# A change to a kernel

A Trainium2 kernel in raw Bass. Each change is traced through the code before it is run; then its result is given, and at the end why.

## The inputs

From the reference program:

~~~python
D_MODEL = 2048
BATCH = 1
SEQ = 512
DEPTH = 1
DEC_BATCH = 8
DEC_SEQ = 8
PAST_LEN = 4096
PAGE_SIZE = 128
N_META = 16
MIX_WIDTH = D_MODEL
GDN_HEAD_DIM = 128
GDN_HEADS = (MIX_WIDTH // 2) // GDN_HEAD_DIM
GDN_KEY_W = GDN_HEADS * GDN_HEAD_DIM
GDN_VAL_W = GDN_HEADS * GDN_HEAD_DIM
HG_HEAD_DIM = 128
HG_EXPAND = 128
HG_HEADS = (MIX_WIDTH - GDN_VAL_W) // HG_HEAD_DIM
HG_KEY_W = HG_HEADS * HG_EXPAND
HG_VAL_W = HG_HEADS * HG_HEAD_DIM
CONV_W = 4
CHUNK = 64
D_FF = 4 * D_MODEL
EPS = 1e-6
SPLIT_SIZES = (GDN_KEY_W, GDN_KEY_W, GDN_VAL_W, GDN_VAL_W, GDN_HEADS, GDN_HEADS,
               HG_KEY_W, HG_KEY_W, HG_VAL_W, HG_VAL_W)
N_IN = 2 * GDN_KEY_W + 2 * GDN_VAL_W + 2 * GDN_HEADS + 2 * HG_KEY_W + 2 * HG_VAL_W
kernel_name = "hymba_gdn_hgrn2_decoder_step"
_drawn_inputs = setup_inputs
def setup_inputs(seed: int = 0) -> dict:
    key = jax.random.key(seed)
    ks = jax.random.split(key, 20)
    f32 = jnp.float32
    nrm = lambda k, shape, s: jax.random.normal(k, shape, f32) * s
    dt = jnp.exp(jax.random.uniform(ks[9], (DEPTH, GDN_HEADS), f32)
                 * (math.log(0.1) - math.log(0.001)) + math.log(0.001))
    return {
        "x_prompt": nrm(ks[0], (BATCH, SEQ, D_MODEL), 1.0),
        "x_sample": nrm(ks[1], (DEC_BATCH, DEC_SEQ, D_MODEL), 1.0),
        "state_gdn_conv": nrm(ks[2], (DEPTH, DEC_BATCH, CONV_W - 1, 3 * GDN_KEY_W), 1.0),
        "state_gdn": nrm(ks[3], (DEPTH, DEC_BATCH, GDN_HEADS, GDN_HEAD_DIM, GDN_HEAD_DIM), 0.1),
        "state_hgrn": nrm(ks[4], (DEPTH, DEC_BATCH, HG_HEADS, HG_EXPAND, HG_HEAD_DIM), 0.5),
        "meta_tokens": nrm(ks[5], (N_META, D_MODEL), 1.0),
        "norm1_w": 1.0 + nrm(ks[6], (DEPTH, D_MODEL), 0.02),
        "w_in": nrm(ks[7], (DEPTH, D_MODEL, N_IN), D_MODEL ** -0.5),
        "conv_w": nrm(ks[8], (DEPTH, CONV_W, 3 * GDN_KEY_W), 0.5),
        "a_log": jnp.log(jax.random.uniform(ks[10], (DEPTH, GDN_HEADS), f32, 1.0, 16.0)),
        "dt_bias": dt + jnp.log(-jnp.expm1(-dt)),
        "gdn_norm_w": 1.0 + nrm(ks[11], (DEPTH, GDN_HEAD_DIM), 0.02),
        "hgrn_lb": nrm(ks[12], (DEPTH, HG_KEY_W), 0.1),
        "hgrn_norm_w": 1.0 + nrm(ks[13], (DEPTH, HG_HEAD_DIM), 0.02),
        "w_out": nrm(ks[14], (DEPTH, MIX_WIDTH, D_MODEL), MIX_WIDTH ** -0.5),
        "norm2_w": 1.0 + nrm(ks[15], (DEPTH, D_MODEL), 0.02),
        "w_up": nrm(ks[16], (DEPTH, D_MODEL, D_FF), D_MODEL ** -0.5),
        "w_down": nrm(ks[17], (DEPTH, D_FF, D_MODEL), D_FF ** -0.5),
        "final_norm_w": 1.0 + nrm(ks[18], (D_MODEL,), 0.02),
    }
def setup_inputs(seed=0):
    import zlib
    import numpy as np
    out = dict(_drawn_inputs(seed))
    spreads = {}
    factors = {'gdn_norm_w': 6.81, 'hgrn_norm_w': 6.804, 'norm2_w': 3.26, 'final_norm_w': 2.834}
    for name, (base, spread) in spreads.items():
        noise = np.random.default_rng([zlib.crc32(name.encode()), seed]).standard_normal(out[name].shape)
        drawn = base * np.exp(spread * noise) if base else spread * noise
        out[name] = __import__('jax').numpy.asarray(drawn.astype(out[name].dtype))
    for name, factor in factors.items():
        out[name] = (out[name] * factor).astype(out[name].dtype)
    return out
~~~

## The kernel

This version passes the check below. Parts that the changes do not touch are left out, as marked.

~~~python
from contextlib import ExitStack
import concourse.bass as bass
from concourse import mybir
F32 = mybir.dt.float32
F32R = mybir.dt.float32r
U8 = mybir.dt.uint8
ALU = mybir.AluOpType
ACT = mybir.ActivationFunctionType
AX = mybir.AxisListType
P = 128
D = 2048
KT = D // P
SB, ST = 8, 8
NS, NM, NP_ = SB * ST, 16, 512
T0 = NS + NM
N = T0 + NP_
HALF = N // 2
NW = 5
HEADS = 8
N_IN = 8208
DFF = 4 * D
# ... lines 22 to 24 left out
PRE = TAPS - 1
# ... lines 26 to 35 left out
TH = TN // 2
KP = KT // 2
FORMS = 7
UP_PAIRS = DFF // P // 2
CHUNKS = UP_PAIRS // KP
PAIRS = UP_PAIRS + CHUNKS * KP
BLOCKS = 6
# ... lines 43 to 45 left out
MLP_U0 = OUT_U0 + 2 * KT
# ... lines 47 to 69 stand in the diff
def form_no(name):
    return F_ORDER.index(name) + 1
# ... lines 72 to 79 left out
def unit_order(h, i):
    return {13: 14, 14: 13}.get(i, i) if h == HEADS - 1 else i
# ... lines 82 to 97 stand in the diff
    return T0 if c == 0 else P
FIRSTS = [(0, NS + 1, ST), (T0, N, 64)]
# ... lines 100 to 106 stand in the diff
    if i or not isinstance(h, int) or h:
        eng.wait_ge(steps.sem, h * steps.n + i)
    steps.done(eng.tensor_tensor(spare[:, 0:1], spare[:, 1:2], spare[:, 1:2], ALU.add), name)
class Steps:
    def __init__(self, sem, names):
        self.sem, self.names, self.n = sem, list(names), len(names)
        self.next = 0
        assert len(set(self.names)) == self.n
    def done(self, ins, name):
        assert self.names[self.next % self.n] == name, (self.names[self.next % self.n], name)
        self.next += 1
        ins.then_inc(self.sem, 1)
    def wait(self, eng, name, h):
        eng.wait_ge(self.sem, h * self.n + (self.names.index(name) + 1))
def spread(stages, first, last):
    n = len(stages)
# ... lines 123 to 131 stand in the diff
             **spread([f"l{b}" for b in LEVELS] + ["o", "out", "st0"], 24, 58)}
START_PE = ["turn0", "turn1", "conv_rows", "vec_rows"] + [f"turn{k}" for k in range(2, KT)] + ["rstd", "cols"]
# ... lines 134 to 146 stand in the diff
GDN_POOL = [f"x{b}" for b in INV]
HG_PE = ["turn_v", "turn_k", "stw", "diag"] + [f"l{b}" for b in LEVELS] + ["o0", "o", "out", "st0"]
# ... lines 149 to 155 left out
def hymba_kernel(nc, io):
    ctx = ExitStack()
    with ctx:
        def sb(name, shape, dt=F32, stack=ctx):
            return stack.enter_context(nc.sbuf_tensor(name, shape, dt))
        def sem(name):
            return ctx.enter_context(nc.semaphore(name))
# ... lines 163 to 178 left out
        ones = sb("ones", [P, P])
# ... lines 180 to 193 left out
        diag = x_tok[:, 0, 0:NW * P].rearrange("p (a b) -> p a b", a=NW)
# ... lines 195 to 235 left out
        qkv = at(3, N)
        rs = at(2, N)
        aT, qkd, xl, tm, tT = (at(NW, P) for _ in range(5))
        pc = at(NW, 64)
        vbt = at(4, P)
        kdt = at(NW, P)
        r0T, r, vn = at(P), at(P), at(P)
        vn0 = r0T
        sc = at(2, P)
        decay = tm
# ... lines 246 to 248 left out
        eb, qe = (conv_f[:, i * N:i * N + N] for i in range(1, 3))
        qe_keb = tmp[:, 2 * N:2 * N + 2 * 3 * CW].rearrange("p (a n) -> p a n", a=2)
        kb, vb, keb = (gate_f[:, i * N:i * N + N] for i in range(3))
        vx = gate_f[:, 0:(SB + 1) * P].rearrange("p (a b) -> p a b", a=SB + 1)
        beta_row, b_row = (t.rearrange("p a b -> p (a b)")[:, 0:N] for t in (kdt, tT))
        go = qkv[:, 0, :]
        top[0] = 3 * CW
        hl, hb, hk = (at(N) for _ in range(3))
        hvx = at(SB + 1, P)
        heb, hkd, h_arg, hkk, hqe = (at(N) for _ in range(5))
# ... lines 259 to 271 left out
                t2 = sb("t2", [P, TH], stack=s2)
# ... lines 273 to 283 left out
                stage = sb("stage", [P, FORMS + 1, TH], stack=s2)
# ... lines 285 to 293 left out
        def form(i):
            f = forms_a[:, i] if i < 3 else forms_b[:, i - 3]
            return f[:, 0], f[:, 1]
        def wblock(n):
            r = BLOCK_AT[n % BLOCKS]
            return w_raw[:, r] if r < RAW else w_raw2[:, r - RAW]
# ... lines 300 to 302 left out
        main = [ctx.enter_context(nc.psum_tensor(f"main{i}", [P, 2, 512], F32)) for i in range(2)]
        mx = ctx.enter_context(nc.psum_tensor("mx", [P, 4, 512], F32))
        mxf = mx[:, :, :].rearrange("p b n -> p (b n)")
# ... lines 306 to 309 left out
        def pbank(p, name):
            b = 1 - p % 2
            return {"a": main[b][:, 0, 0:TH], "b": main[b][:, 1, 0:TH], "c": mx[:, b, 0:TH]}[name]
# ... lines 313 to 318 left out
        def sum_slot(p, n):
            return first_sums[:, n - 1] if p == 0 and n < 3 else w_sum[:, 0 if n == 1 else 1]
# ... lines 321 to 326 left out
        s_hi = sem("weights_hi")
        s_lo = sem("weights_lo")
        s_unit = sem("unit_done")
# ... lines 330 to 337 left out
        s_gst = sem("gdn_state_loaded")
# ... lines 339 to 355 left out
        s_v = [sem(f"block_loaded{i}") for i in range(BLOCKS)]
        s_ws = sem("weight_sum_made")
        s_fhi = sem("form_hi")
        s_flo = sem("form_lo")
        s_fraw = [sem(f"form_loaded{i}") for i in range(FORMS)]
# ... lines 361 to 380 left out
        gpe, gact, gdve, gpool = (Steps(sem("gdn_pe"), GDN_PE), Steps(sem("gdn_act"), GDN_ACT),
                                  Steps(sem("gdn_dve"), GDN_DVE), Steps(sem("gdn_pool"), GDN_POOL))
# ... lines 383 to 397 left out
        def _(sp):
# ... lines 399 to 472 left out
            for i, (k0, k1) in enumerate(((4, 5), (5, KP))):
                for j in range(2):
                    rows = slice(2 * k0 + j, 2 * k1 + j - 1, 2)
                    sp.dma_start(x1_half(j, 0)[:, k0:k1, 0:NS], xT_dram[:, rows, 0:NS]).then_inc(s_xT[i], 16)
                    sp.dma_start(x1_half(j, 0)[:, k0:k1, NS:TH], xT_dram[:, rows, T0:NM + TH]).then_inc(s_xT[i], 16)
                    sp.dma_start(x1_half(j, 1)[:, k0:k1, :], xT_dram[:, rows, NM + TH:N]).then_inc(s_xT[i], 16)
                    if i or j:
                        out_load(v)
                        v += 1
# ... lines 482 to 498 stand in the diff
                    m = 2 * ((p - UP_PAIRS) % KP) + j // 2
                    q, i = window(p)[0], 0
                    while i < KP:
                        n_ = min(KP - i, UP_PAIRS - q)
                        src = w_down[:, 2 * q + j % 2:2 * (q + n_ - 1) + j % 2 + 1:2, m * P:m * P + P]
                        sp.dma_start(wblock(n)[:, i:i + n_, :], src).then_inc(s_v[n % BLOCKS], 16)
                        q, i = 0, i + n_
                    return
                sp.dma_start(wblock(n), src).then_inc(s_v[n % BLOCKS], 16)
            def load_form(i):
                sp.wait_ge(s_unit, unit_of(UP_PAIRS - 1, i) + 1)
                sp.wait_ge(s_ust[0], 16 * (KP // 2))
                sp.wait_ge(s_ust[1], 16 * (KP // 2))
                sp.dma_start(form(i)[1].bitcast(F32), u_dram[0:KP, UB[i]].rearrange("k p n -> p k n")).then_inc(s_fraw[i], 16)
            def load_z(p):
                d = p - UP_PAIRS
                if d < 2:
                    sp.wait_ge(s_ust[0], 16 * (UP_PAIRS // 2))
                    sp.wait_ge(s_x1st[0], 16 * KP)
                    sp.wait_ge(s_x1st[1], 16 * KP)
# ... lines 519 to 533 stand in the diff
            sp.dma_start(xfin[:, :, :, :], x1_dram[0:KP - 1].rearrange("k p a n -> p k a n")).then_inc(s_xfin, 16)
            yp = io["y_prompt"][0].rearrange("(c p) d -> c p d", p=P)
            ys = io["y_sample"].rearrange("b t d -> (b t) d")
            for c in range(NW):
                rows = NS if c == 0 else P
# ... lines 539 to 545 left out
        def _(pool):
# ... lines 547 to 587 left out
            for i, b in enumerate(LEVELS):
                right = masks[:, i, :].rearrange("p (n t b) -> p n t b", t=2, b=b)[:, :, 1, :]
# ... lines 590 to 734 left out
        def win(ap, c, n=P):
            return ap[:, w0(c):w0(c) + n]
# ... lines 737 to 751 left out
        def bank(i, a, n, rows=P):
            return mx[0:rows, i, a:a + n]
        def wins(i, n=NW, w=P):
            return mxf[:, 512 * i:512 * i + n * w].rearrange("p (c t) -> p c t", c=n)
# ... lines 756 to 760 left out
        def _(pe):
            mm = pe.matmul
# ... lines 763 to 796 left out
            def start_k(k):
                if k % UK == 0:
                    pe.wait_ge(s_lo, k // UK + 1)
                pe.wait_ge(s_k_hi, k + 1)
                pe.wait_ge(s_k_lo, k + 1)
                ins = ktile(mains(0), k // UK, k % UK, k, k == 0, k == KT - 1)
# ... lines 803 to 815 stand in the diff
            def spread_rstd():
                cdve.wait(pe, "diag", 0)
# ... lines 818 to 835 left out
            def turns(i, src, cs):
                for n_, c in enumerate(cs):
                    ins = pe.transpose(mxf[:, 512 * i + n_ * P:512 * i + n_ * P + P], src(c), ident[:, :])
                return ins
            def t_levels(b):
                return range(NW) if b <= 8 else range(1, NW)
            def gdn(stage, h, first):
# ... lines 843 to 851 left out
                elif stage == "norms":
# ... lines 853 to 857 left out
                    gpe.done(token_sums(2, rs[:, 1, :]), "norms")
# ... lines 859 to 868 stand in the diff
                    W(gdve, "at")
# ... lines 870 to 884 stand in the diff
                elif stage[0] == "p" and stage != "p64":
# ... lines 886 to 897 left out
                elif stage[:2] == "tp" and stage != "tp64":
                    b = int(stage[2:])
# ... lines 900 to 906 stand in the diff
                elif stage[0] == "t" and stage[1:].isdigit():
# ... lines 908 to 1019 left out
            def conv_in(h, first):
# ... lines 1021 to 1023 left out
                n_ = 3 * SB * PRE
# ... lines 1025 to 1052 left out
            def out_step(q, v, k, first, last_, unit_end):
                if q in (0, EARLY):
                    pe.wait_ge(s_k_lo, KT + K_ORDER.index(k) + 1)
                u_ = OUT_U0 + v
# ... lines 1057 to 1069 left out
            for st in HG_STAGES:
                hg(st, HEADS - 1, None)
                while filled < FILL_TO.get(st, 0):
                    out_tile(*next(early))
# ... lines 1074 to 1079 stand in the diff
                out = pbank(p, "abacaba"[i])
                t = p - UP_PAIRS
                for k in ks:
                    if t > 0 and k == KP - 1 and i in (0, 3):
                        pe.wait_ge(s_flo, step_forms(t, i // 3))
                    if p == 0 and i < 3:
                        pe.wait_ge(s_flo, form_no(f"{i}_{k}"))
                    kx = k if t < 0 else window(p)[k] % KP
                    for n, (w, x) in enumerate(((hi_slot(u_), f_hi), (hi_slot(u_), f_lo), (w_lo[:, u_ % 2], f_hi))):
                        ins = mm(out, w[:, k, :], x[:, kx, :], start=i in (0, 1, 3) and k == 0 and n == 0,
                                 stop=k == KP - 1 and n == 2, skip_group_check=True)
# ... lines 1091 to 1097 stand in the diff
                        if p:
# ... lines 1099 to 1104 left out
                if i == 3 and p == 0:
                    pe.wait_ge(s_ws, 2)
                if i == 4:
# ... lines 1108 to 1115 stand in the diff
            part_product(0, 0, range(KP - 1))
# ... lines 1117 to 1124 left out
            for p in range(PAIRS):
# ... lines 1126 to 1132 stand in the diff
                             skip_group_check=True)
                return ins
            def turn_tiles(c, m0, m1):
                n_ = NS if c == 0 else P
                for m in range(m0, m1):
# ... lines 1138 to 1140 left out
                    rows = xfin[:, m // 2, 2 * j:2 * j + 2, :] if m < KT - 2 else z[:, (PAIRS - 1) % 2, 2 * j:2 * j + 2, :]
# ... lines 1142 to 1162 left out
        def _(act):
# ... lines 1164 to 1419 left out
            def form_hi(name):
                i, k = int(name[0]), name[1:]
                f_hi = form(i)[0]
# ... lines 1423 to 1461 left out
            def mlp_hi(p, i):
                u_ = unit_of(p, i)
# ... lines 1464 to 1476 stand in the diff
            def copy_product(p, n):
                i, dst = ((0, 0), (1, 3), (2, 1))[n]
                act.wait_ge(s_unit, unit_of(p, i) + 1)
                if p == 0 and n == 0:
                    act.wait_ge(s_flo, form_no("3a"))
# ... lines 1482 to 1496 left out
            def z_finish(p, r):
# ... lines 1498 to 1501 left out
                rows = z[:, p % 2, 2 * r:2 * r + 2, :]
                A(two(zsq[:, r, :]), rows, ACT.Square).then_inc(s_zq, 1)
                act.wait_ge(s_zq, 2 * e + r + 1)
                A(rows, rows, ACT.Copy, scale=final_w[:, 2 * e + r:2 * e + r + 1]).then_inc(s_zf, 1)
# ... lines 1506 to 1518 stand in the diff
                    if t == 2:
                        act.wait_ge(s_ust[1], 16 * (UP_PAIRS // 2))
                    else:
                        act.wait_ge(s_flo, step_forms(t - 1, group))
                act.dma_start(dst, src).then_inc(s_step[group], 16)
            def step_hi(t, group):
                q = (t + KP - 1) % KP
                i0, i1 = (4, 8) if group else (0, 3)
                f = forms_b if group else forms_a
                act.wait_ge(s_step[group], 16 * t)
                act.wait_ge(s_unit, unit_of(UP_PAIRS + t - 1, 6 if group else 2) + 1)
                A(f[:, :, 0, q, :], f[:, :, 1, q, :].bitcast(F32) if t == 1 else stage[:, i0:i1, :], ACT.Copy).then_inc(s_fhi, 1)
            def slot(p, i):
# ... lines 1532 to 1559 stand in the diff
                    if i == 0:
# ... lines 1561 to 1568 left out
            mlp_hi(0, 0)
# ... lines 1570 to 1580 stand in the diff
            form_hi("4b")
            act.wait_ge(s_n2, 1)
            A(two(rstd), main[0][:, :, 0:TH], ACT.Ln, bias=eps[:, :], scale=1.0 / D).then_inc(s_n2l, 1)
# ... lines 1584 to 1603 left out
            for c in range(NW):
                rows = NS if c == 0 else P
# ... lines 1606 to 1610 left out
        def _(dve):
# ... lines 1612 to 1657 left out
            def end_arg(out, b, rows=P):
                for o, v in ((seq(out), seq(b)), (out[:, NS:T0].unsqueeze(1), b[:, NS:T0].unsqueeze(1)),
                             (prompt(out), prompt(b))):
                    n_, t = v.shape[1], v.shape[2]
                    ins = TT(o, v[:, :, t - 1:t].to_broadcast([rows, n_, t]), v, ALU.subtract)
                return ins
# ... lines 1664 to 1729 left out
            def gdn(stage, h, first):
# ... lines 1731 to 1767 left out
                elif stage == "scores":
# ... lines 1769 to 1775 stand in the diff
                    done(TT(tT, ident[:, :].unsqueeze(1).to_broadcast([P, NW, P]), tT, ALU.subtract), "tt1")
                    W(gdve, "tt1")
                    done(turned(tm, tT, 0), "tr1")
# ... lines 1779 to 1789 stand in the diff
                    W(gpe, stage)
                    c0 = 0 if b <= 8 else 1
# ... lines 1792 to 1859 left out
            def take_level(i, h):
# ... lines 1861 to 1868 left out
                c0 = 0 if b < 8 else 1
# ... lines 1870 to 1873 left out
                right = ha[:, c0:, :].rearrange("p c (n t b) -> p (c n) t b", t=2, b=b)[:, :, 1, :]
# ... lines 1875 to 1877 left out
            def hg(stage, h, nxt):
# ... lines 1879 to 1883 left out
                elif stage == "gates":
# ... lines 1885 to 1894 left out
                    W(hdve, "k0")
# ... lines 1896 to 1904 stand in the diff
                    level_arg(0, h)
# ... lines 1906 to 1918 left out
                    done(dve.tensor_copy(hkdt, wins(2)), "kdt")
# ... lines 1920 to 2064 left out
            def form_lo(name):
                i, k = int(name[0]), name[1:]
                f_hi, f_lo = form(i)
                f_hi = f_hi.bitcast(F32)
                src = {0: x1_half(0, 0), 1: x1_half(0, 0), 3: x1_half(1, 0), 4: x1_half(0, 1), 5: x1_half(1, 1),
                       6: x1_half(0, 0)}.get(i)
                dve.wait_ge(s_fhi, form_no(name))
                if i < 3:
                    k = int(k[1:])
                    ins = TT(f_lo[:, k, :], t2[:, :] if i == 2 else src[:, k, :], f_hi[:, k, :], ALU.subtract)
                elif k == "a":
                    ins = TT(f_lo[:, 0:KP - 1, :], src[:, 0:KP - 1, :], f_hi[:, 0:KP - 1, :], ALU.subtract)
                elif name == "4b":
                    ins = TT(f_lo[:, KP - 1, :], src[:, KP - 1, :], f_hi[:, KP - 1, :], ALU.subtract)
                elif k == "b":
                    ins = STT(f_lo[:, KP - 1, :], src[:, KP - 1, :], norm2_w[:, KT - 1:KT], f_hi[:, KP - 1, :], ALU.mult,
                              ALU.subtract)
                else:
                    ins = TT(f_lo, src, f_hi, ALU.subtract)
                ins.then_inc(s_flo, 1)
# ... lines 2085 to 2102 left out
            for v in range(EARLY, 2 * KT):
# ... lines 2104 to 2108 left out
                for m in range(KT):
# ... lines 2110 to 2117 left out
                                token_form(k, n)
# ... lines 2119 to 2127 stand in the diff
                    if p == 1:
# ... lines 2129 to 2141 stand in the diff
                    ins = TT(a21, a11, a21, ALU.subtract)
# ... lines 2143 to 2149 stand in the diff
                        dve.wait_ge(s_sqs, KT)
                    ins = TT(sum_slot(p, 3), a12, sum_slot(p, 2), ALU.subtract)
# ... lines 2152 to 2161 stand in the diff
                if p >= UP_PAIRS:
                    o = z[:, p % 2]
                    dve.wait_ge(s_unit, unit_of(p, i) + 1)
                    if i == 0:
                        dve.wait_ge(s_zin[p % 2], 16 * ((p - UP_PAIRS) // 2 + 1))
# ... lines 2167 to 2192 left out
            def u_forms(p, n):
                g = ub[:, p % 2]
                if n == 0:
                    dve.wait_ge(s_sqr, 2 * p + 2)
                    TT(g[:, 1:6:4, :], g[:, 3:7:3, :], g[:, 0:4:3, :], ALU.subtract).then_inc(s_uf, 1)
                else:
                    dve.wait_ge(s_uf, 3 * p + 1)
                    TT(g[:, 2, :], g[:, 6, :], g[:, 1, :], ALU.subtract).then_inc(s_uf, 1)
                    dve.wait_ge(s_uf, 3 * p + 2)
# ... lines 2202 to 2209 stand in the diff
            def step_lo(t, group):
                q = (t + KP - 1) % KP
                f = forms_b if group else forms_a
                dve.wait_ge(s_fhi, step_forms(t, group))
# ... lines 2214 to 2250 stand in the diff
            token_form(KP - 1, 1)
# ... lines 2252 to 2255 left out
            form_lo("1_7")
# ... lines 2257 to 2274 stand in the diff
            for p in range(1, PAIRS):
# ... lines 2276 to 2281 left out
            for c in range(NW):
                rows = NS if c == 0 else P
# ... lines 2284 to 2309 left out
~~~

## The check

Each version is built for the chip and then run in the instruction-level simulator with its race detector on. The run must end, and the outputs must be finite and agree with the reference within bounds. A version can fail by a data race, a semaphore race, a deadlock, NaN or inf, wrong values, a read of memory that it has not written, or a refusal by the build. The simulator fills memory that was never written with NaN and refuses most reads of bytes that still belong to an earlier tile. The race detector takes semaphore waits and drains, with what follows from them, as order. Queue order serves between TensorE's matmuls and transposes, except in the row-tile case below; on another engine it does not order a compute instruction's write after an earlier compute instruction's read, whatever the distance. It also counts as data races, when nothing orders them, two engines on one PSUM bank and 32-partition quadrant, reads included; two matmuls from different row tiles of one tiling mode into one bank and quadrant; and two Pool instructions in which different Q7 cores both read or both write the same 16 partitions, the cores being counted from each operand's start partition. A wait on an engine's compute instruction covers its earlier compute instructions. Most reads of SBUF or PSUM bytes last written under another tensor's name are refused, padding included.

## Change 1, to the kernel above

~~~diff
--- before.py
+++ after.py
@@ -47,23 +47,22 @@
 K_ORDER = list(range(KT))
 MIX_GROUPS = [(0, 4), (4, 7), (8, 12), (12, 15)]
 UB = [0, 1, 2, 4, 5, 6, 7]
-BLOCK_AT = [0, 1, 2, 3, 4, 5]
-FIRST_BLOCKS = [2, 3, 0, 1]
+BLOCK_AT = [2, 3, 0, 1, 4, 5]
 PLANE = KP * N
 SPLITS_HI = {"gates": (7,), "l2": (8,), "l4": (9,), "l8": (10,), "l16": (11,), "l32": (12,), "l64": (13,), "o": (14,), "out": (15,)}
 SPLITS_LO = {"l4": (8,), "l8": (9,), "l16": (10,), "l32": (11,), "l64": (12,), "o": (13, 14), "out": (15,)}
 EARLY = 8
 EARLY_HI = {"diag": 1, "l2": 2, "l8": 3, "l32": 4, "l64": 5, "o": 6}
 EARLY_LO = {"gates_b": 0, "diag": 1, "l2": 2, "l8": 3, "l32": 4, "l64": 5, "o": 6}
-FILL_TO = {"gates": 7, "turn_v": 15, "turn_k": 19, "diag": 21, "l1": 24, "l2": 29, "l4": 34, "l8": 39, "l16": 45, "l32": 51,
+FILL_TO = {"gates": 7, "turn_v": 15, "turn_k": 19, "diag": 21, "l1": 26, "l2": 30, "l4": 34, "l8": 39, "l16": 45, "l32": 51,
            "l64": 56, "o": 60, "out": 64, "st0": 71}
-OUT_STEPS = ([(q, k) for q in range(2) for k in range(KP - 1)] + [(q, KP - 1) for q in range(2)]
+OUT_STEPS = ([(0, k) for k in range(KP - 1)] + [(1, k) for k in range(5)] + [(0, KP - 1)] + [(1, k) for k in range(5, KP)]
              + [(q, k) for q in range(2, EARLY) for k in range(KP)]
              + [(q, k) for q in range(EARLY, 2 * EARLY) for k in range(KP, KT)]
              + [(q, k) for q in range(2 * EARLY, EARLY + KT) for k in range(KT)])
 PART_AT = [(0, 288), (11520, 288), (576, 288), (1152, 288), (10592, 288), (12200, 288), (12776, 288), (11168, 2184)]
 F_ORDER = ([f"{i}_{k}" for k in range(KP - 1) for i in range(3)]
-           + ["0_7", "3a", "1_7", "5a", "4a", "3b", "2_7", "4b", "5b", "6"])
+           + ["0_7", "3a", "1_7", "5a", "3b", "2_7", "4a", "4b", "5b", "6"])
 VEC_ROWS = 3 * KT + HEADS + 2
 def unit_of(p, i):
     return MLP_U0 + FORMS * p + i
@@ -82,16 +81,22 @@
 def out_done(q):
     return OUT_U0 + last_unit(q) + 1
 STEPS = PAIRS - UP_PAIRS
-FIRST_FORMS = len(F_ORDER) + FORMS
+CHUNK_ORDER = ["c0", "c1", "c2", "c3", "s0", "c4", "c5", "s1", "c6"]
 def window(p):
     return [(p - UP_PAIRS + i) % UP_PAIRS for i in range(KP)]
+def block_of(p, quadrant):
+    return 4 * p + (quadrant + 2) % 4
 def block_loads(n):
     p = n // 4
     return 2 if p >= UP_PAIRS and p - UP_PAIRS + KP > UP_PAIRS else 1
 def block_count(n):
     return 16 * sum(block_loads(m) for m in range(n % BLOCKS, n + 1, BLOCKS))
+def chunk_no(name):
+    return len(F_ORDER) + CHUNK_ORDER.index(name) + 1
 def step_forms(t, group):
-    return FIRST_FORMS + 2 * (t - 1) + 1 + group
+    return chunk_no(f"s{group}") if t == 1 else len(F_ORDER) + len(CHUNK_ORDER) + 2 * (t - 2) + 1 + group
+def split_no(p, i):
+    return unit_of(p, i) + 1 - (FORMS if p > UP_PAIRS else 0)
 def w0(c):
     return 0 if c == 0 else T0 + P * (c - 1)
 def wn(c):
@@ -100,7 +105,8 @@
 N_FIRST = sum(len(range(*r)) for r in FIRSTS)
 EDGE_STEPS = (len(LEVELS) - 1) * (3 + NW)
 X_LAG = 4
-WARM = 12
+WARM = 18
+WARM_AT = {1: 7, 4: 11}
 MASK_STEPS = 5 + 2 + 4 + 5 + 4 + 1 + len(LEVELS) * (3 + NW) + NW
 def settle(eng, spare, steps, name, h):
     i = steps.names.index(name)
@@ -123,9 +129,9 @@
     return {s: first + (i * (last - first)) // max(n - 1, 1) for i, s in enumerate(stages)}
 INV = [b for b in LEVELS if b > 1]
 T_STEPS = [f"{s}{b}" for b in INV[:-1] for s in (("p", "tp", "t") if b == 32 else ("p", "tp"))]
-GDN_STAGES = {"gates": 0, "conv_out": 4, "gates_z": 8, "norms": 15, "rows": 16, "scores": 20, "turn_v": 22, "turn_k": 23, "ws0": 23,
+GDN_STAGES = {"gates": 0, "conv_out": 4, "gates_z": 8, "norms": 15, "rows": 16, "scores": 20, "qs0": 21, "ws0": 22, "turn_v": 23, "turn_k": 23,
               "p2": 24, "tp2": 25, "p4": 26, "tp4": 27, "p8": 28, "tp8": 29, "p16": 30, "tp16": 31, "turn_r0": 32,
-              "p32": 33, "tp32": 34, "t32": 35, "p64": 37, "tp64": 38, "vn0": 39, "st0": 40,
+              "p32": 33, "tp32": 34, "t32": 36, "p64": 37, "tp64": 38, "vn0": 39, "st0": 40,
               "ws_1": 42, "vn_1": 44, "st_1": 45, "ws_2": 46, "vn_2": 47, "st_2": 48,
               "ws_3": 51, "vn_3": 52, "st_3": 53, "ws_4": 54, "vn_4": 55, "st_4": 56, "stb": 58, "out": 61}
 HG_STAGES = {"gates": 0, "conv_in": 5, "gates_b": 8, "turn_v": 10, "turn_k": 18, "stw": 20, "diag": 22,
@@ -134,13 +140,13 @@
 START_ACT = ["ln", "exp", "a", "lb", "b_exp", "b_ln", "b_sig", "s_exp", "s_ln", "e_exp"]
 START_DVE = ["zero", "x0", "x1", "params", "ssq0"] + [f"x{k}" for k in range(2, KT)] + ["ssum", "diag", "rstd", "lb0", "lb1", "lb2", "lb3",
              "one_lb", "dt", "clamp", "abs", "soft", "g", "b", "e_arg", "cols"]
-GDN_PE = (["conv_in", "conv_out", "norms", "scores", "turn_v", "turn_k", "ws0"] + T_STEPS[:8] + ["turn_r0"] + T_STEPS[8:]
+GDN_PE = (["conv_in", "conv_out", "norms", "scores", "qs0", "ws0", "turn_v", "turn_k"] + T_STEPS[:8] + ["turn_r0"] + T_STEPS[8:]
           + ["p64", "tp64", "vn0", "o0", "st0"] + [f"{s}_{c}" for c in range(1, NW) for s in ("ws", "vn", "st", "o")]
           + ["stb", "out"])
 GDN_ACT = (["exp", "ln", "sig", "conv_out", "zexp", "zln", "square", "zsig", "decay", "eb", "rln", "rexp", "vt"] + [f"p{b}" for b in INV[:-2]] + ["r0", "p32", "t32", "p64", "vn0"]
            + [f"{s}_{c}" for c in range(1, NW) for s in ("vn", "o")] + ["osq", "oln", "oexp"])
 GDN_DVE = (["conv_in", "conv_0", "conv_1", "conv_2", "last", "diff", "clamp", "zclamp", "qkv", "zs", "dm", "vb", "kn",
-            "kb", "qn", "keb", "qe", "at", "qkd", "tt0", "tt1", "tr1", "kd", "o0s", "r0", "t2", "tr2", "t4", "tr4", "t8", "tr8", "t16", "tr16", "t32", "sb_scale"]
+            "kb", "qn", "keb", "qe", "at", "qkd", "tt0", "tt1", "tr1", "o0s", "r0", "kd", "t2", "tr2", "t4", "tr4", "t8", "tr8", "t16", "tr16", "t32", "sb_scale"]
            + ["tt64", "vx0", "sc_0", "o0"] + [f"{s}_{c}" for c in range(1, 3) for s in ("r", "sc")] + ["vx"]
            + [f"{s}_{c}" for c in range(3, NW) for s in ("r", "sc")]
            + ["sb", "y1", "y"])
@@ -482,17 +488,19 @@
             for v in range(v, 2 * KT):
                 out_load(v)
             def load_block(n):
-                p, j = n // 4, n % 4
+                p, j = n // 4, (n + 2) % 4
                 if n < 4:
-                    sp.wait_ge(s_lo, MLP_U0 - 4 + FIRST_BLOCKS.index(n) + 1)
+                    sp.wait_ge(s_lo, MLP_U0 - 4 + n + 1)
                 elif n < BLOCKS:
                     sp.wait_ge(s_flo, form_no("4b"))
                 else:
                     q, f = (n - BLOCKS) // 4, (n - BLOCKS) % 4
-                    if f < 2:
-                        sp.wait_ge(s_ws, 4 * q + 3 + f if q else 4)
-                    else:
-                        sp.wait_ge(s_lo, unit_of(q, 4 if f == 2 else 6) + 1)
+                    if f > 1:
+                        sp.wait_ge(s_ws, 4 * q + 1 + f)
+                    elif q != UP_PAIRS:
+                        sp.wait_ge(s_lo, split_no(q, 6 if f else 4))
+                    if q == UP_PAIRS:
+                        sp.wait_ge(s_unit, unit_of(q, (4, 6, 0, 3)[f]) + 1)
                 if p < UP_PAIRS:
                     src = w_up[:, j % 2:KT:2, (2 * p + j // 2) * P:(2 * p + j // 2) * P + P]
                 else:
@@ -519,15 +527,24 @@
                 else:
                     sp.wait_ge(s_zst[p % 2], 16 * (d // 2))
                 sp.dma_start(z[:, p % 2], x1_dram[d % KP]).then_inc(s_zin[p % 2], 16)
-            for n in FIRST_BLOCKS + [6, 7, 4, 5] + list(range(8, 4 * PAIRS)):
+            first = 4 * UP_PAIRS
+            for n in range(first + 2):
                 load_block(n)
-                p = n // 4 - 1 if n % 4 == 0 else PAIRS - 1 if n == 4 * PAIRS - 1 else 0
-                for i in {4 * UP_PAIRS + 2: (0, 1), 4 * UP_PAIRS + 4: (2,)}.get(n, ()):
-                    load_form(i)
-                if p >= UP_PAIRS:
-                    load_z(p)
-                for i in {4 * UP_PAIRS + 4: (3, 4), 4 * UP_PAIRS + 5: (5, 6)}.get(n, ()):
-                    load_form(i)
+            load_form(0)
+            load_form(1)
+            load_block(first + 4)
+            load_block(first + 5)
+            load_block(first + 2)
+            for i in range(2, 5):
+                load_form(i)
+            load_block(first + 3)
+            load_form(5)
+            load_z(UP_PAIRS)
+            load_form(6)
+            for n in range(first + 6, 4 * PAIRS):
+                load_block(n)
+                if n % 4 == 2:
+                    load_z(n // 4)
             sp.wait_ge(s_unit, unit_of(PAIRS - 1, 1) + 1)
             for r in range(2):
                 sp.wait_ge(s_zst[r], 16 * (CHUNKS * KP // 2 - r))
@@ -803,13 +820,18 @@
                 if k % UK == UK - 1:
                     ins.then_inc(s_unit, 1)
             pe.wait_ge(s_mask, 1)
-            for _ in range(WARM):
-                mm(main[0][:, 0, 0:P], ones[:, :], ones[:, :], start=True, stop=True)
+            def warm(n):
+                for _ in range(n):
+                    mm(main[0][:, 0, 0:P], ones[:, :], ones[:, :], start=True, stop=True)
+            warm(WARM)
             pe.wait_ge(s_mask, 5)
             for k in range(KT + X_LAG):
+                if k == 4:
+                    warm(WARM_AT[k])
                 if k < KT:
                     turn_x(k)
                 if k == 1:
+                    warm(WARM_AT[k])
                     turn_rows()
                 if k >= X_LAG:
                     start_k(k - X_LAG)
@@ -859,10 +881,10 @@
                 elif stage == "rows":
                     pass
                 elif stage == "scores":
-                    for i, right, made in ((0, kb, "kb"), (2, qkv[:, 0, :], "qn")):
+                    for o, right, made in ((0, kb, "kb"), (NW * P, qkv[:, 0, :], "qn")):
                         W(gdve, made)
                         for c in range(NW):
-                            ins = mm(mxf[:, 512 * i + c * P:512 * i + c * P + P], win(qkv[:, 1, :], c), win(right, c),
+                            ins = mm(mxf[:, o + c * P:o + c * P + P], win(qkv[:, 1, :], c), win(right, c),
                                      start=True, stop=True)
                     gpe.done(ins, "scores")
                 elif stage == "turn_v":
@@ -870,15 +892,15 @@
                     gpe.done(turns(0, lambda c: win(vb, c), range(1, NW)), "turn_v")
                 elif stage == "turn_k":
                     W(gdve, "qkd")
-                    gpe.done(turns(2, lambda c: win(qkv[:, 1, :], c), range(NW)), "turn_k")
-                elif stage == "ws0":
+                    gpe.done(turns(1, lambda c: win(qkv[:, 1, :], c), range(NW)), "turn_k")
+                elif stage in ("qs0", "ws0"):
                     W(gdve, "qe")
                     pe.wait_ge(s_gst, h * 16 + 16)
-                    both = bank(1, 0, 2 * NS).rearrange("p (a n) -> p a n", a=2)
-                    for b in range(SB):
+                    both = bank(3, P, 2 * NS).rearrange("p (a n) -> p a n", a=2)
+                    for b in range(SB // 2) if stage == "qs0" else range(SB // 2, SB):
                         ins = mm(both[:, :, ST * b:ST * b + ST], state[:, b, :], qe_keb[:, :, ST * b:ST * b + ST],
                                  start=True, stop=True)
-                    gpe.done(ins, "ws0")
+                    gpe.done(ins, stage)
                 elif stage == "turn_r0":
                     W(gdve, "r0")
                     gpe.done(pe.transpose(bank(3, 3 * P, P), r0T, ident[:, :]), "turn_r0")
@@ -900,7 +922,7 @@
                     W(gact, f"p{b}")
                     W(gdve, f"tr{b // 2}")
                     if b == 2:
-                        W(gdve, "r0")
+                        W(gdve, "kd")
                     for c in t_levels(b):
                         ins = mm(bank(1, 64 * c, 64), tT[:, c, :], pc[:, c, :], start=True, stop=True)
                     gpe.done(ins, stage)
@@ -1074,6 +1096,15 @@
                     filled += 1
             for q, k in early:
                 out_tile(q, k)
+            def weight_source(p, i):
+                return (wblock(block_of(p, {0: 0, 3: 1, 4: 2, 6: 3}[i])) if i in (0, 3, 4, 6)
+                        else sum_slot(p, {1: 1, 2: 2, 5: 3}[i]))
+            def raw_product(p, i):
+                w, x = weight_source(p, i), form(i)[1].bitcast(F32)
+                for k in range(KP):
+                    ins = mm(pbank(p, "abacaba"[i]), w[:, k, :], x[:, window(p)[k] % KP, :], start=i in (0, 1, 3) and k == 0,
+                             stop=k == KP - 1, skip_group_check=True)
+                ins.then_inc(s_unit, 1)
             def part_product(p, i, ks):
                 f_hi, f_lo = form(i)
                 u_ = unit_of(p, i)
@@ -1091,7 +1122,15 @@
                     if k == KP - 1:
                         ins.then_inc(s_unit, 1)
             def product_waits(p, i):
-                pe.wait_ge(s_lo, unit_of(p, i) + 1)
+                if p != UP_PAIRS:
+                    pe.wait_ge(s_lo, split_no(p, i))
+                else:
+                    pe.wait_ge(s_fraw[i], 16)
+                    if i in (0, 3, 6):
+                        n = block_of(p, {0: 0, 3: 1, 6: 3}[i])
+                        pe.wait_ge(s_v[n % BLOCKS], block_count(n))
+                    else:
+                        pe.wait_ge(s_ws, 4 * p + {1: 1, 2: 2, 4: 3, 5: 4}[i])
                 if i == 0:
                     if p < 2:
                         pe.wait_ge(s_evac, OUT_T0 + EARLY + KT - 1 + p)
@@ -1108,8 +1147,8 @@
                     pe.wait_ge(s_tc, 3 * p + 3) if up else pe.wait_ge(s_ev, ev_no(p, 3))
                 if i == 6:
                     pe.wait_ge(s_ev, ev_no(p, 2 if up else 5))
-                if p == UP_PAIRS:
-                    pe.wait_ge(s_flo, len(F_ORDER) + i + 1)
+                if p == UP_PAIRS + 1:
+                    pe.wait_ge(s_flo, chunk_no(f"c{i}"))
                 if p == 0 and i >= 3:
                     pe.wait_ge(s_flo, form_no({3: "3b", 4: "4b", 5: "5b", 6: "6"}[i]))
             product_waits(0, 0)
@@ -1126,7 +1165,10 @@
                 for i in range(FORMS):
                     if p or i > 1:
                         product_waits(p, i)
-                        part_product(p, i, range(KP))
+                        if p == UP_PAIRS:
+                            raw_product(p, i)
+                        else:
+                            part_product(p, i, range(KP))
             def sums_of(ap, first, last_):
                 for c in range(NW):
                     ins = mm(main[1][:, 0, c:c + 1], twin(ap, c), ones[:, 0:1], start=first and c == 0, stop=last_,
@@ -1464,13 +1506,15 @@
                 if i in (1, 2, 4, 5):
                     n_ = {1: 1, 2: 2, 4: 3, 5: 4}[i]
                     act.wait_ge(s_ws, 4 * p + n_)
-                    src = wblock(4 * p + 2) if i == 4 else sum_slot(p, {1: 1, 2: 2, 5: 3}[i])
+                    src = wblock(block_of(p, 2)) if i == 4 else sum_slot(p, {1: 1, 2: 2, 5: 3}[i])
                 else:
-                    n_ = 4 * p + {0: 0, 3: 1, 6: 3}[i]
+                    n_ = block_of(p, {0: 0, 3: 1, 6: 3}[i])
                     act.wait_ge(s_v[n_ % BLOCKS], block_count(n_))
                     src = wblock(n_)
                 if u_ == MLP_U0 + 1:
                     act.wait_ge(s_flo, form_no("3a"))
+                elif p == UP_PAIRS + 1 and i < 3:
+                    act.wait_ge(s_unit, unit_of(UP_PAIRS, 0))
                 else:
                     act.wait_ge(s_unit, u_ - 1 if u_ == MLP_U0 else u_ - 2)
                 A(hi_slot(u_), src, ACT.Copy).then_inc(s_hi, 1)
@@ -1506,13 +1550,14 @@
             def chunk_hi(i):
                 act.wait_ge(s_fraw[i], 16)
                 f_hi, f_lo = form(i)
-                A(f_hi, f_lo.bitcast(F32), ACT.Copy).then_inc(s_fhi, 1)
+                A(f_hi[:, 1:, :], f_lo[:, 1:, :].bitcast(F32), ACT.Copy).then_inc(s_fhi, 1)
             def step_load(t, group):
                 q = (t + KP - 1) % UP_PAIRS
                 i0, i1 = (4, 8) if group else (0, 3)
                 act.wait_ge(s_ust[q % 2], 16 * (q // 2 + 1))
                 src = u_dram[q, i0:i1].rearrange("f p n -> p f n")
                 if t == 1:
+                    act.wait_ge(s_unit, unit_of(UP_PAIRS, 6 if group else 2) + 1)
                     dst = (forms_b if group else forms_a)[:, :, 1, q % KP, :].bitcast(F32)
                 else:
                     dst = stage[:, i0:i1, :]
@@ -1532,28 +1577,33 @@
                 up = p < UP_PAIRS
                 if up and 2 <= i <= 4:
                     copy_product(p, i - 2)
+                t = p - UP_PAIRS
                 if i < FORMS - 1:
-                    mlp_hi(p, i + 1)
-                elif p + 1 < PAIRS:
+                    if t:
+                        mlp_hi(p, i + 1)
+                elif p + 1 < PAIRS and t not in (-1, 0):
                     mlp_hi(p + 1, 0)
                 if p and i < 2:
                     if p - 1 < UP_PAIRS:
                         u_square(p - 1, i)
                     elif p - 1 >= PAIRS - KP:
                         z_finish(p - 1, i)
-                t = p - UP_PAIRS
-                if t == -1 and i >= 5:
-                    chunk_hi(i - 5)
-                if t == 0 and i < 5:
-                    chunk_hi(i + 2)
-                if t == 0 and i == 4:
-                    step_load(1, 0)
-                if t == 0 and i == 6:
-                    step_hi(1, 0)
+                if t == 0:
+                    if i < 4:
+                        chunk_hi(i)
+                    if i == 3:
+                        step_load(1, 0)
+                    if i == 5:
+                        step_hi(1, 0)
+                        chunk_hi(4)
+                    if i == 6:
+                        mlp_hi(p + 1, 0)
+                        chunk_hi(5)
                 if t == 1 and i == 1:
                     step_load(1, 1)
                 if t == 1 and i == 2:
                     step_hi(1, 1)
+                    chunk_hi(6)
                 if t > 1 and i == 1:
                     step_hi(t, 1)
                 if 0 < t < STEPS - 1:
@@ -1570,11 +1620,11 @@
             form_hi("1_7")
             form_hi("5a")
             mlp_hi(0, 1)
-            form_hi("4a")
             square(KT - 1)
             form_hi("3b")
+            form_hi("2_7")
             mlp_hi(0, 2)
-            form_hi("2_7")
+            form_hi("4a")
             copy_product(0, 0)
             mlp_hi(0, 3)
             copy_product(0, 1)
@@ -1769,7 +1819,7 @@
                     W(gpe, "scores")
                     W(gdve, "dm")
                     done(TT(aT, wins(0), decay, ALU.mult), "at")
-                    done(TT(qkd, wins(2), decay, ALU.mult), "qkd")
+                    done(TT(qkd, mxf[:, NW * P:2 * NW * P].rearrange("p (c t) -> p c t", c=NW), decay, ALU.mult), "qkd")
                     W(gdve, "at")
                     done(TT(tT, aT, masks[:, 0:1, :].to_broadcast([P, NW, P]), ALU.mult), "tt0")
                     W(gdve, "tt0")
@@ -1779,11 +1829,11 @@
                 elif stage == "turn_k":
                     W(gpe, "turn_k")
                     e = e_col[:, :, h + HEADS:h + HEADS + 1] if isinstance(h, int) else e_col[:, :, bass.ds(h + HEADS, 1)]
-                    done(TT(kdt, wins(2), e.to_broadcast([P, NW, P]), ALU.mult), "kd")
+                    done(TT(kdt, wins(1), e.to_broadcast([P, NW, P]), ALU.mult), "kd")
                 elif stage == "ws0":
                     W(gpe, "ws0")
-                    done(dve.tensor_copy(go[:, 0:NS], bank(1, 0, NS)), "o0s")
-                    TT(r0T[:, 0:NS], vb[:, 0:NS], bank(1, NS, NS), ALU.subtract)
+                    done(dve.tensor_copy(go[:, 0:NS], bank(3, P, NS)), "o0s")
+                    TT(r0T[:, 0:NS], vb[:, 0:NS], bank(3, P + NS, NS), ALU.subtract)
                     done(dve.tensor_copy(r0T[:, NS:P], vb[:, NS:P]), "r0")
                 elif stage[:2] == "tp" and stage != "tp64":
                     b = int(stage[2:])
@@ -1896,9 +1946,9 @@
                     done(TT(hk, hk, heb, ALU.mult), "k")
                 elif stage == "gates_b":
                     W(hdve, "b")
-                    done(end_arg(hkd, hb), "kdarg")
                     if nxt is None:
                         split_lo(7)
+                    done(end_arg(hkd, hb), "kdarg")
                     W(hact, "kdexp")
                     W(hdve, "k")
                     done(TT(hkd, hkd, hk, ALU.mult), "kd")
@@ -2119,9 +2169,9 @@
                     if v == at_v + 2:
                         form_lo(f"{1 + m % 2}_{k}")
             def weight_sum(p, n):
-                a11, a12, a21, a22 = (wblock(4 * p + j) for j in range(4))
+                a11, a12, a21, a22 = (wblock(block_of(p, j)) for j in range(4))
                 def loaded(j):
-                    dve.wait_ge(s_v[(4 * p + j) % BLOCKS], block_count(4 * p + j))
+                    dve.wait_ge(s_v[block_of(p, j) % BLOCKS], block_count(block_of(p, j)))
                 if n == 1:
                     loaded(2)
                     loaded(3)
@@ -2129,13 +2179,18 @@
                         dve.wait_ge(s_sqs, KT)
                     if p:
                         dve.wait_ge(s_ws, 4 * p - 2)
-                        dve.wait_ge(s_lo, unit_of(p - 1, 1) + 1)
+                        if p == UP_PAIRS + 1:
+                            dve.wait_ge(s_unit, unit_of(UP_PAIRS, 1) + 1)
+                        else:
+                            dve.wait_ge(s_lo, split_no(p - 1, 1))
                     ins = TT(sum_slot(p, 1), a21, a22, ALU.add)
                 elif n == 2:
                     loaded(0)
                     dve.wait_ge(s_ws, 4 * p + 1)
-                    if p:
-                        dve.wait_ge(s_lo, unit_of(p - 1, 5) + 1)
+                    if p == UP_PAIRS + 1:
+                        dve.wait_ge(s_unit, unit_of(UP_PAIRS, 5) + 1)
+                    elif p:
+                        dve.wait_ge(s_lo, split_no(p - 1, 5))
                     ins = TT(sum_slot(p, 2), sum_slot(p, 1), a11, ALU.subtract)
                 elif n == 3:
                     dve.wait_ge(s_ws, 4 * p + 1)
@@ -2143,7 +2198,10 @@
                 else:
                     loaded(1)
                     dve.wait_ge(s_ws, 4 * p + 2)
-                    dve.wait_ge(s_lo, unit_of(p, 2) + 1)
+                    if p == UP_PAIRS:
+                        dve.wait_ge(s_unit, unit_of(p, 2) + 1)
+                    else:
+                        dve.wait_ge(s_lo, split_no(p, 2))
                     if p == 0:
                         dve.wait_ge(s_tf, 4 * KP)
                         dve.wait_ge(s_n2, 1)
@@ -2152,10 +2210,10 @@
                 ins.then_inc(s_ws, 1)
             def mlp_lo(p, i):
                 u_ = unit_of(p, i)
-                src = (wblock(4 * p + {0: 0, 3: 1, 4: 2, 6: 3}[i]) if i in (0, 3, 4, 6)
+                src = (wblock(block_of(p, {0: 0, 3: 1, 4: 2, 6: 3}[i])) if i in (0, 3, 4, 6)
                        else sum_slot(p, {1: 1, 2: 2, 5: 3}[i]))
-                dve.wait_ge(s_hi, u_ + 1)
-                dve.wait_ge(s_unit, u_ - 1)
+                dve.wait_ge(s_hi, split_no(p, i))
+                dve.wait_ge(s_unit, unit_of(UP_PAIRS, 0) if p == UP_PAIRS + 1 and i < 2 else u_ - 1)
                 TT(w_lo[:, u_ % 2], src, hi_slot(u_).bitcast(F32), ALU.subtract).then_inc(s_lo, 1)
             def take(p, i):
                 a, b, c = (pbank(p, n) for n in "abc")
@@ -2202,8 +2260,9 @@
                     TT(g[:, 7, :], g[:, 4, :], g[:, 2, :], ALU.subtract).then_inc(s_uf, 1)
             def chunk_lo(i, half):
                 f_hi, f_lo = form(i)
-                ks = slice(half * (KP // 2), (half + 1) * (KP // 2))
-                dve.wait_ge(s_fhi, len(F_ORDER) + i + 1)
+                ks = slice(5, KP) if half else slice(1, 5)
+                dve.wait_ge(s_fhi, chunk_no(f"c{i}"))
+                dve.wait_ge(s_unit, unit_of(UP_PAIRS, i) + 1)
                 ins = TT(f_lo[:, ks, :], f_lo[:, ks, :].bitcast(F32), f_hi[:, ks, :].bitcast(F32), ALU.subtract)
                 if half:
                     ins.then_inc(s_flo, 1)
@@ -2214,37 +2273,56 @@
                 lo_ = f[:, :, 1, q, :]
                 TT(lo_, lo_.bitcast(F32) if t == 1 else stage[:, 4:8, :] if group else stage[:, 0:3, :],
                    f[:, :, 0, q, :].bitcast(F32), ALU.subtract).then_inc(s_flo, 1)
+            def raw_step(p, i):
+                if i == 1:
+                    weight_sum(p, 3)
+                if 2 <= i <= 5:
+                    chunk_lo(i - 2, 0)
+                    chunk_lo(i - 2, 1)
+                if i == 3:
+                    weight_sum(p, 4)
+                if i == 6:
+                    weight_sum(p + 1, 1)
+                    step_lo(1, 0)
+                    chunk_lo(4, 0)
+                    chunk_lo(4, 1)
+            def step_after_raw(p, i):
+                if i == 0:
+                    weight_sum(p, 2)
+                if i in (1, 2):
+                    chunk_lo(5, i - 1)
+                if i == 2:
+                    step_lo(1, 1)
+                if i in (4, 5):
+                    chunk_lo(6, i - 4)
             def slot(p, i):
+                t = p - UP_PAIRS
                 if i >= 2:
                     take(p, i - 2)
                 elif p:
                     take(p - 1, i + 5)
-                mlp_lo(p, i)
-                if i == 1:
-                    weight_sum(p, 3)
-                if i == 3:
-                    weight_sum(p, 4)
-                if p == 0 and i == 6:
-                    weight_sum(1, 1)
-                    weight_sum(1, 2)
-                elif p and i >= 5 and p + 1 < PAIRS:
-                    weight_sum(p + 1, i - 4)
+                if t == 0:
+                    raw_step(p, i)
+                else:
+                    if (p, i) != (0, 5):
+                        mlp_lo(p, i)
+                    if t == 1:
+                        step_after_raw(p, i)
+                    if i == 1:
+                        weight_sum(p, 3)
+                    if i == 3:
+                        weight_sum(p, 4)
+                    if p == 0 or t == -1:
+                        if i == 6:
+                            weight_sum(p + 1, 1)
+                            weight_sum(p + 1, 2)
+                    elif i >= 5 and p + 1 < PAIRS:
+                        weight_sum(p + 1, i - 4)
                 if 0 < p <= UP_PAIRS and i in (2, 4):
                     u_forms(p - 1, i // 2 - 1)
-                t = p - UP_PAIRS
-                if t == -1 and i == 6:
-                    chunk_lo(0, 0)
-                if t == 0:
-                    for f, half in {0: [(0, 1)], 1: [(1, 0), (1, 1)], 2: [(2, 0), (2, 1)], 3: [(3, 0), (3, 1)],
-                                    4: [(4, 0), (4, 1)], 5: [(5, 0), (5, 1)], 6: [(6, 0), (6, 1)]}[i]:
-                        chunk_lo(f, half)
-                if t == 1 and i == 0:
-                    step_lo(1, 0)
-                if t == 1 and i == 3:
-                    step_lo(1, 1)
                 if t > 1 and i == 2:
                     step_lo(t, 1)
-                if 0 < t < STEPS - 1 and i == 4:
+                if 0 < t < STEPS - 1 and i == (6 if t == 1 else 4):
                     step_lo(t + 1, 0)
             weight_sum(0, 1)
             form_lo("0_7")
@@ -2257,18 +2335,19 @@
             form_lo("5a")
             mlp_lo(0, 1)
             out_evac(EARLY + KT - 1)
-            form_lo("4a")
             form_lo("3b")
             token_form(KP - 1, 2)
-            mlp_lo(0, 2)
             form_lo("2_7")
             token_form(KP - 1, 3)
             token_form(KP - 1, 4)
+            mlp_lo(0, 2)
+            weight_sum(0, 4)
             mlp_lo(0, 3)
+            form_lo("4a")
             form_lo("4b")
             mlp_lo(0, 4)
-            weight_sum(0, 4)
             form_lo("5b")
+            mlp_lo(0, 5)
             form_lo("6")
             slot(0, 5)
             slot(0, 6)
~~~

### Trace

1. Hunks in order.
   - Constants: `BLOCK_AT`, `FILL_TO`, `OUT_STEPS`, `F_ORDER`. Helpers: `CHUNK_ORDER`, `block_of`, `chunk_no`, `split_no`.
   - `WARM` and `WARM_AT`, in main[0] bank 0.
   - GDN stages: `qs0` split from `ws0`, both moved from mx bank 1 to bank 3; second score tile at column 640; `turn_k` at bank 1.
   - SP: `load_block` waits and order, `load_form`, `load_z`.
   - PE: warm loops, scores, `tp2` wait, `raw_product` for p = UP_PAIRS, `product_waits`.
   - ACT: `mlp_hi`, `chunk_hi` from row 1 on, `step_load` wait, slot order, start order.
   - DVE: `qkd`/`kd`/`o0s` sources, `split_lo(7)` earlier, `weight_sum`, `mlp_lo`, `chunk_lo`, `raw_step`, `step_after_raw`, start order.

2. GDN banks. Scores write columns 0-639 and 640-1279 (banks 0-2). `qs0` and `ws0` write 1664-1791 (bank 3) while DVE reads banks 0-2 for `at` and `qkd`: no shared bank. `turn_v` writes bank 0 after "at"; `qkd` starts at 640, bank 1. `turn_k` writes 512-1151 (banks 1 and 2) after `W(gdve, "qkd")`. `kd` reads `wins(1)`, the same columns. `tp2` writes bank 1 and now waits for "kd". `turn_r0` writes bank 3 after "r0", which follows `o0s`. `qs0` waits "qe", which follows "keb" on DVE. These bank handovers close. The bank of the `p` stages is left out.

3. Step names. `GDN_PE` has scores, qs0, ws0, turn_v, turn_k; the stage numbers 20, 21, 22, 23, 23 give that order. `GDN_DVE` has tr1, o0s, r0, kd, matching. `go[:, 0:NS]` is overwritten after scores read q, and "ws0" on PE comes after scores. The handling of "qs0" in hidden branches of ACT and DVE is left out.

4. Out steps. Steps 0-6 are (0,0..6), 7-11 are (1,0..4), 12 is (0,7), 13-15 are (1,5..7). Each (1,k) follows (0,k), which carries the `s_k_lo` wait. Unit 0 still ends before unit 1. `FILL_TO` l1 = 26 now reaches (3,1). The code that splits unit 3 is left out, so whether it can be late enough to block PE is not decided by the print.

5. Warm matmuls. The k = 1 and k = 4 groups precede `start_k(0)`, whose first matmul has start. They therefore destroy no partial sum. The bank of `turn_rows` is left out.

6. Block numbering. Load n carries quadrant (n+2)%4, and `block_of(p, 0..3)` = 4p+2, 4p+3, 4p, 4p+1. Loads 0-3 land at positions 2, 3, 0, 1, as before. Load n replaces n-6. Is each reader finished?
   - f = 0 (quadrant 2): lo of unit 4, after the in-place sum 3.
   - f = 1 (quadrant 3): lo of unit 6.
   - f = 2 (quadrant 0): `s_ws` 4q+3, a DVE instruction behind `mlp_lo(q,0)` for q > 0 (not `UP_PAIRS`).
   - f = 3 (quadrant 1): `s_ws` 4q+4, behind `mlp_lo(q,3)` for q > 0 (not `UP_PAIRS`).

7. For q = 0, `weight_sum(0, 4)` now precedes `mlp_lo(0, 3)`, so `s_ws` >= 4 alone does not protect block 3 from load 9. SP has already executed the wait of load 6, `s_lo` >= split_no(0,4), and of load 7, split_no(0,6). Lo of units 0 and 3 is earlier than both, so loads 8 and 9 are ordered.

8. First unit start. F_ORDER ends 0_7, 3a, 1_7, 5a, 3b, 2_7, 4a, 4b, 5b, 6. Printed ACT order is 1_7, 5a, 3b, 2_7, 4a; DVE follows with 4b, 5b, 6. `form_no("4b")` keeps its position and its preceding set. `weight_sum(0, 4)` waits `s_lo` of (0,2), just issued, `s_tf` behind `token_form(KP - 1, 4)`, and `s_n2`. The increment of `s_n2` is left out. `mlp_lo(0, 5)` is skipped in slot(0,5), so each unit is split once.

9. Pair UP_PAIRS loads. SP order is first, +1, forms 0 and 1, +4, +5, +2, forms 2-4, +3, form 5, z, form 6, then +6. Load +4 needs `s_ws` 4(UP_PAIRS-1)+3 and +5 needs the fourth sum; neither depends on +2. Load +2 needs lo (UP_PAIRS-1,4). `weight_sum(UP_PAIRS, 2)` in slot (UP_PAIRS-1,6) needs +2: reachable. For +6..+9 the unit waits are 4, 6, 0, 3, exactly the raw PE readers of quadrants 2, 3, 0, 1. No cycle.

10. Raw operands. `raw_product` multiplies an F32 block or sum by `form(i)[1].bitcast(F32)`, filled by `load_form` and waited for by `s_fraw`. Units 0, 3, 6 wait blocks; 1, 2, 4, 5 wait sums 1, 2, 3, 4. Row window is 0..7 at t = 0. Sum slot 1 is rewritten after unit 1, slot 2/3 after unit 2 and unit 5. Start flags match `part_product`, and each unit increments `s_unit` once.

11. Counters. Seven units make no hi or lo split, so later counts are unit_of+1-7: `split_no` says that for DVE, PE and SP. For (UP_PAIRS+1, 0..2) ACT waits `s_unit` >= unit_of(UP_PAIRS,0): every old reader of the hi slots is done. For i = 3 the u-2 wait covers unit 0. `mlp_lo` i < 2 likewise, i >= 2 by u-1.

12. Chunk forms. Can `chunk_hi` damage a raw read? It writes f_hi only; its last reader was unit (UP_PAIRS-1,i), before the form load. `chunk_lo` writes f_lo after unit (UP_PAIRS,i). Row 0 is replaced by `step_load(1, group)` after unit 2 or 6, and `chunk_hi` touches rows 1-7 only. ACT order: c0-c3, s0, c4, c5, s1, c6. DVE: c0-c3 in slots 2-5, s0 and c4 in slot 6, c5 then s1 by slot 2, c6 in slots 4-5, the next step in slot 6. Both equal CHUNK_ORDER.

13. Cycle test at t = 1. PE unit 0 needs c0 and s0, done by DVE in the raw pair. Unit 3 needs s1, in DVE slot 2, whose `take` needs unit 0 and the z load. Unit 5 needs c5, earlier. Unit 6 needs c6, in slot 5, whose `take` needs unit 3. `weight_sum(p, 2)` in slot 0 needs load +6, which needs unit (UP_PAIRS,4). Everything advances. `load_z` runs at n%4 == 2: p = UP_PAIRS+1 through PAIRS-1, each once.

14. Weighing. No printed line gives a race, a miscount or a cycle. Residual doubt is hidden: unit 3's split against fill 26, the place of `s_n2`, and `turn_rows`' bank. The riskiest new access is DVE's overwrite of f_lo after raw products, closed by `dve.wait_ge(s_unit, unit_of(UP_PAIRS, i) + 1)`. The forecast is a pass.

Verdict before the run: it passes the check (chance of passing: 75 in 100).

### Result

The version passed the check. It also gave the right result on a Trainium2 chip.

## Why change 1 passed

A near version failed with a data race:

~~~text
PsumBankConflict: PSUM bank conflict (core 0): PE WRITE(mx) and the earlier DVE READ(mx) both use PSUM bank 7, partitions 0-31, and nothing orders them: the earlier instruction is DVE instruction #136 and engine PE is only synchronized with DVE instructions through #134.
Prior Instruction I-28373 : DVE TensorTensor out=[dt.float32@tmp_set+7296:[[12200, 128], [1, 640]]] in=[dt.float32@mx_set+1024:[[2048, 128], [1, 640]], dt.float32@tmp_set+8576:[[12200, 128], [1, 640]]] op=AluOpType.mult  update:S[gdn_dve]++1
[cut]
~~~

From that version to this one:

~~~diff
--- before.py
+++ after.py
@@ -882,8 +882,8 @@
                     pass
                 elif stage == "scores":
-                    for i, right, made in ((0, kb, "kb"), (2, qkv[:, 0, :], "qn")):
+                    for o, right, made in ((0, kb, "kb"), (NW * P, qkv[:, 0, :], "qn")):
                         W(gdve, made)
                         for c in range(NW):
-                            ins = mm(mxf[:, 512 * i + c * P:512 * i + c * P + P], win(qkv[:, 1, :], c), win(right, c),
+                            ins = mm(mxf[:, o + c * P:o + c * P + P], win(qkv[:, 1, :], c), win(right, c),
                                      start=True, stop=True)
                     gpe.done(ins, "scores")
@@ -893,5 +893,5 @@
                 elif stage == "turn_k":
                     W(gdve, "qkd")
-                    gpe.done(turns(2, lambda c: win(qkv[:, 1, :], c), range(NW)), "turn_k")
+                    gpe.done(turns(1, lambda c: win(qkv[:, 1, :], c), range(NW)), "turn_k")
                 elif stage in ("qs0", "ws0"):
                     W(gdve, "qe")
@@ -922,4 +922,6 @@
                     W(gact, f"p{b}")
                     W(gdve, f"tr{b // 2}")
+                    if b == 2:
+                        W(gdve, "kd")
                     for c in t_levels(b):
                         ins = mm(bank(1, 64 * c, 64), tT[:, c, :], pc[:, c, :], start=True, stop=True)
@@ -1818,5 +1820,5 @@
                     W(gdve, "dm")
                     done(TT(aT, wins(0), decay, ALU.mult), "at")
-                    done(TT(qkd, wins(2), decay, ALU.mult), "qkd")
+                    done(TT(qkd, mxf[:, NW * P:2 * NW * P].rearrange("p (c t) -> p c t", c=NW), decay, ALU.mult), "qkd")
                     W(gdve, "at")
                     done(TT(tT, aT, masks[:, 0:1, :].to_broadcast([P, NW, P]), ALU.mult), "tt0")
@@ -1828,5 +1830,5 @@
                     W(gpe, "turn_k")
                     e = e_col[:, :, h + HEADS:h + HEADS + 1] if isinstance(h, int) else e_col[:, :, bass.ds(h + HEADS, 1)]
-                    done(TT(kdt, wins(2), e.to_broadcast([P, NW, P]), ALU.mult), "kd")
+                    done(TT(kdt, wins(1), e.to_broadcast([P, NW, P]), ALU.mult), "kd")
                 elif stage == "ws0":
                     W(gpe, "ws0")
~~~

The easiest place to break was mx bank 3. `qs0` and `ws0` now write `bank(3, P, 2 * NS)`, columns 1664 to 1791, after only `W(gdve, "qe")` and the state load. DVE's `at` and `qkd` come later than `qe`. The line that keeps this right is the score offset `NW * P`: `qkd` reads `mxf[:, NW * P:2 * NW * P]`, columns 640 to 1279, banks 1 and 2.

The near version read `wins(2)`. Its message shows `mx_set+1024` with 640 elements, columns 1024 to 1663, which reach bank 3. With the four `main` banks in front, that is PSUM bank 7. DVE #136 is the `qkd` multiply; the PE write is likely the first `qs0` matmul, ordered only through #134, likely `qe`. The columns are disjoint, yet the bank and quadrant are shared. The check counts that as a race, and the Trainium skill's PSUM page calls it a collision on the chip.

The move then puts `turn_k` and `kd` in banks 1 and 2. `W(gdve, "qkd")` guards the transposes, and the added `W(gdve, "kd")` holds `tp2`'s bank 1 write behind the `kd` read.

The trace in hindsight. The forecast was right. Step 2 decided it: scores end at column 1279, `qs0` starts at 1664, `turn_k` covers 512 to 1151, and `tp2` waits for `kd`; all four recount correctly. Step 14 named the `f_lo` overwrite as the riskiest access instead of this bank; its closing line is there.



Steps 2, 3, 4, 5 and 8 left points to unprinted lines: the `p` stages' bank, the `qs0` branches, the split behind fill 26, the bank of `turn_rows`, and the increment of `s_n2`. The pass settles these for the check, and the chip run gave the right result.

To carry over. When a PSUM write moves to another bank and in front of DVE reads it used to follow, list every bank those reads span, including a 640-column window's spill into the next bank. When the reads are moved to clear it, recheck the next writer of the banks they now occupy.
